# A change to a kernel

A Trainium2 kernel in raw Bass for eight cores. Each change is traced through the code before it is run; then its result is given, and at the end why.

## The inputs

From the reference program:

~~~python
D_MODEL = 1024
BATCH = 4
SEQ = 8192
DEPTH = 1
MEM_LEN = 256
MIX_WIDTH = D_MODEL
ATT_WIDTH = MIX_WIDTH // 2
CONV_WIDTH = MIX_WIDTH - ATT_WIDTH
ATT_HEADS = 4
ATT_HEAD_DIM = ATT_WIDTH // ATT_HEADS
QK_DIM = ATT_HEAD_DIM // 2
QK_TOTAL = ATT_HEADS * 2 * QK_DIM
CONV_GROUPS = 4
CONV_GROUP_DIM = CONV_WIDTH // CONV_GROUPS
CONV_KERNEL = 31
IN_COLS = 2 * QK_TOTAL + ATT_WIDTH + 2 * CONV_WIDTH
MEM_HEADS = 4
MEM_HEAD_DIM = D_MODEL // MEM_HEADS
D_FF = -(-8 * D_MODEL // (3 * 256)) * 256
Q_BLOCK = 128
LN_EPS = 1e-5
DEEPNORM_ALPHA = (2 * DEPTH) ** 0.25
DEEPNORM_BETA = (8 * DEPTH) ** -0.25
def setup_inputs(seed: int = 0) -> dict:
    key = jax.random.key(seed)
    ks = iter(jax.random.split(key, 40))
    def nrm(shape, scale):
        return jax.random.normal(next(ks), shape, jnp.float32) * scale
    def gain(shape):
        return 1.0 + nrm(shape, 0.02)
    L = DEPTH
    d = {}
    d["x"] = nrm((BATCH, SEQ, D_MODEL), 1.0)
    d["mem"] = nrm((BATCH, MEM_LEN, D_MODEL), 1.0)
    d["in_norm_g"] = gain((D_MODEL,))
    d["in_norm_b"] = nrm((D_MODEL,), 0.02)
    d["w_in"] = nrm((L, D_MODEL, IN_COLS), D_MODEL ** -0.5)
    d["lambda_q1"] = nrm((L, QK_DIM), 0.1)
    d["lambda_k1"] = nrm((L, QK_DIM), 0.1)
    d["lambda_q2"] = nrm((L, QK_DIM), 0.1)
    d["lambda_k2"] = nrm((L, QK_DIM), 0.1)
    d["subln_g"] = gain((L, ATT_HEAD_DIM))
    d["conv_w"] = nrm((L, CONV_KERNEL, CONV_WIDTH), CONV_KERNEL ** -0.5)
    d["conv_b"] = nrm((L, CONV_WIDTH), 0.02)
    d["conv_norm_g"] = gain((L, CONV_WIDTH))
    d["conv_norm_b"] = nrm((L, CONV_WIDTH), 0.02)
    d["w_pw"] = nrm((L, CONV_WIDTH, CONV_WIDTH), CONV_WIDTH ** -0.5)
    d["b_pw"] = nrm((L, CONV_WIDTH), 0.02)
    d["w_o"] = nrm((L, MIX_WIDTH, D_MODEL), DEEPNORM_BETA * MIX_WIDTH ** -0.5)
    d["ln1_g"] = gain((L, D_MODEL))
    d["ln1_b"] = nrm((L, D_MODEL), 0.02)
    d["w_q_mem"] = nrm((L, D_MODEL, D_MODEL), D_MODEL ** -0.5)
    d["w_kv_mem"] = nrm((L, D_MODEL, 2 * D_MODEL), D_MODEL ** -0.5)
    d["w_o_mem"] = nrm((L, D_MODEL, D_MODEL), DEEPNORM_BETA * D_MODEL ** -0.5)
    d["ln2_g"] = gain((L, D_MODEL))
    d["ln2_b"] = nrm((L, D_MODEL), 0.02)
    d["w_gate"] = nrm((L, D_MODEL, D_FF), D_MODEL ** -0.5)
    d["w_up"] = nrm((L, D_MODEL, D_FF), D_MODEL ** -0.5)
    d["w_down"] = nrm((L, D_FF, D_MODEL), DEEPNORM_BETA * D_FF ** -0.5)
    d["ln3_g"] = gain((L, D_MODEL))
    d["ln3_b"] = nrm((L, D_MODEL), 0.02)
    return d
~~~

## The kernel

This version passes the check below. Parts that the changes do not touch are left out, as marked.

~~~python
import math
from collections import namedtuple
from contextlib import ExitStack
import numpy as np
import ml_dtypes
import concourse.bass as bass
import concourse.mybir as mybir
from concourse.bass_utils import run_bass_kernel_spmd
F32 = mybir.dt.float32
BF16 = mybir.dt.bfloat16
AF = mybir.ActivationFunctionType
ALU = mybir.AluOpType
# ... lines 13 to 17 left out
NQT = 8
DFF = 2816
NFT = 22
MEM = 256
EPS = 1e-5
# ... lines 23 to 30 left out
C_CB, C_CNG, C_CNB, C_BPW, C_SUB, C_CW = 48, 52, 56, 60, 64, 65
NCOLP = 192
class Sig:
# ... lines 34 to 39 left out
    def mark(self, *key):
        self.n += self.step
        self.val[key] = self.n
        return self.sem, self.step
    def at(self, *key):
        return self.sem, self.val.get(key, 0) if self.filling else self.val[key]
    def now(self):
        return self.sem, self.n
# ... lines 48 to 54 left out
    def wait_ge(self, sem, val):
        if val > self.seen.get(id(sem), 0):
            self.seen[id(sem)] = val
            self.h.wait_ge(sem, val)
# ... lines 59 to 63 left out
    def mark(self):
        return self.off
    def reset(self, m):
        self.off = m
    def alloc(self, shape, dt):
        n = 1
        for s in shape[1:]:
            n *= s
        esz = 2 if dt == BF16 else 4
        size = (n * esz + 63) // 64 * 64
        assert self.off + size <= self.nbytes, ("SBUF arena overflow", self.off, size, self.nbytes)
        v = self.U[0:shape[0], self.off // 2:self.off // 2 + (n * esz) // 2]
        self.off += size
        if dt == F32:
            v = v.bitcast(F32)
        if len(shape) == 3:
            v = v.rearrange("p (a b) -> p a b", a=shape[1])
        elif len(shape) == 4:
            v = v.rearrange("p (a b c) -> p a b c", a=shape[1], b=shape[2])
        return v
UNITS = [(J, hh, G, m) for J in range(NQT) for hh in range(4) for G in range(J + 1) for m in range(8)]
NU = len(UNITS)
# ... lines 86 to 101 left out
def make_plan():
# ... lines 103 to 105 left out
    for J in range(NQT):
        u0, n = FIRST_OF[J, 0], 32 * (J + 1)
        parts = [(kd, a, b, p, np_) for kd, a, b, np_ in pieces_of(J + 1) for p in range(np_)] if J + 1 < NQT else []
        done = 0
# ... lines 110 to 142 left out
def iteration(it):
    m = it if it < NQT else None
    a = it - 1 if it else None
    if a is None:
        front = [("mtp", dt) for dt in range(8)] + [("kc", nt) for nt in range(8)] + [("vc", v) for v in range(4)]
        back = []
    else:
        front = [("fgu", a, ft) for ft in range(NFT)]
        back = [("fd", a, nh, s) for nh in range(2) for s in range(6)]
    out = []
    def fill(q, n):
        for _ in range(n):
            if q:
                out.append(q.pop(0))
    def mix(*s):
        if m is not None:
            out.append(s)
# ... lines 160 to 168 left out
    if a is None:
        fill(front, 8)
    for ct in range(1, 4):
        fill(front, 1)
        mix("glu", m, ct)
# ... lines 174 to 176 left out
    fill(front, 1)
    ffn("r3", a, 2, 3)
    if a:
# ... lines 180 to 191 stand in the diff
    fill(front, 1)
    mix("pw", m)
    fill(front, 1)
    mix("wo", m, 0, 0)
    mix("wo", m, 0, 1)
    fill(front, 2)
    mix("wo", m, 1, 0)
    mix("wo", m, 1, 1)
    for tb in range(4):
        mix("lns", m, 1, tb)
        fill(front, 1)
    for tb in range(4):
# ... lines 204 to 224 left out
    for tb in range(4):
# ... lines 226 to 228 left out
    for tb in range(4):
        mix("z", m, 2, tb)
    fill(back, len(back))
    for tb in range(4):
# ... lines 233 to 236 left out
MSLABS = []
FSLABS = []
# ... lines 239 to 248 left out
NM, NF = 17, 34
# ... lines 250 to 264 left out
def banks_of(s):
    k = s[0]
    if k in ("gluh", "glu"):
        b = 6 if k == "gluh" else 4 + 2 * (s[2] % 2)
        return [b, b + 1]
# ... lines 270 to 276 stand in the diff
        return [4 + s[2] % 4]
    if k == "pw" or k in ("wo", "om") and s[3] == 0:
        return [4, 5, 6, 7]
# ... lines 280 to 295 left out
BANK_PREV = {}
_held = {}
for _s in SCHED:
# ... lines 299 to 314 stand in the diff
    nc = bass.Bass("TRN2", target_bir_lowering=False)
    def din(name, shape, dt=F32):
        return nc.dram_tensor(name, list(shape), dt, kind="ExternalInput").ap()
    xkv = din("xkv", [SEQ, D])
    memd = din("mem", [MEM, D])
    w_in = din("w_in", [D, 2560])
    w_pw = din("w_pw", [512, 512])
    w_o = din("w_o", [D, D])
    w_q_mem = din("w_q_mem", [D, D])
    w_kv_mem = din("w_kv_mem", [D, 2 * D])
    w_o_mem = din("w_o_mem", [D, D])
    w_gate = din("w_gate", [D, DFF])
    w_up = din("w_up", [D, DFF])
    w_down = din("w_down", [DFF, D])
    colp_d = din("colp", [128, NCOLP])
    rowp_d = din("rowp", [8, D])
    lamv_d = din("lamv", [4, 64])
    ident_d = din("ident", [128, 128], BF16)
    dmask_d = din("dmask", [128, 128], BF16)
    kones_d = din("kones", [128, 128], BF16)
# ... lines 335 to 345 stand in the diff
        ARENA_BYTES = 212800
        U = st.enter_context(nc.sbuf_tensor("U", [128, ARENA_BYTES // 2], BF16))
        AR = Arena(U, ARENA_BYTES)
        PSt = [st.enter_context(nc.psum_tensor("PS%d" % i, [128, 1024], F32)) for i in range(4)]
        REG = [PSt[i // 2][:, (i % 2) * 512:(i % 2 + 1) * 512] for i in range(8)]
        def bank_bf(bk):
            return REG[bk].bitcast(BF16)
        colp = AR.alloc([128, NCOLP], F32)
        ident = AR.alloc([128, 128], BF16)
# ... lines 355 to 359 left out
        lamv = AR.alloc([128, 4, 64], F32)
        sc = AR.alloc([128, 16], F32)
        lamt = AR.alloc([128, 2, 64], F32)
        ones_bf = AR.alloc([128, 128], BF16)
# ... lines 364 to 400 left out
        gluT = AR.alloc([128, 4, 4, 160], BF16)
        nb = [AR.alloc([128, 4, 128], BF16) for _ in range(2)]
# ... lines 403 to 405 left out
        siluT = AR.alloc([128, 4, 512], BF16)
        cT = AR.alloc([128, 4, 512], BF16)
# ... lines 408 to 410 left out
        memT = AR.alloc([128, 8, MEM], BF16)
        AR.reset(cmark)
        PTc = [AR.alloc([128, 2, 512], BF16) for _ in range(2)]
# ... lines 414 to 421 stand in the diff
        nmr = AR.alloc([128, 4, 4], F32)
        stc = AR.alloc([128, 4, 6], F32)
        mvc = AR.alloc([128, 4, 4, 2], F32)
        vtc = AR.alloc([128, 4], F32)
# ... lines 426 to 428 left out
        xT = AR.alloc([128, 8, 640], BF16)
        R = [AR.alloc([128, 4, D], F32) for _ in range(2)]
        kcT = AR.alloc([128, 8, MEM], BF16)
# ... lines 432 to 437 stand in the diff
            if k == "gluh":
                return T.dve_glu.at(s[1], "h") if bk == 6 else T.act_glu.at(s[1], "h")
# ... lines 440 to 445 stand in the diff
            if k == "tp":
                return (T.act_tp if s[3] % 2 else T.dve_tp).at(*s[1:4])
            if k == "q":
# ... lines 449 to 493 left out
        def sp_phase_b(h, w):
# ... lines 495 to 505 left out
            def load_att(ck):
                h.dma_start(out=attT, in_=bass.AP(at_d.tensor, ck * 512, [
                    [NOWN, 128], [128 * NOWN, 4], [1, 512]])).then_inc(*T.atin.mark(ck))
            def load_rows(ck, li):
                for rb in range(2):
                    h.dma_start(out=gbt[li % 2][rb], in_=bass.AP(rowp_d.tensor, (2 * li + rb) * D,
                                                                 [[0, 128], [1, D]])).then_inc(
                        *(T.g1 if li % 2 else T.g0).mark(ck, li))
            w.wait_ge(*T.pe_pv.at(LASTU))
# ... lines 515 to 522 stand in the diff
                    if ring == "m" and i + NMS < len(MSLABS):
                        w.wait_ge(*slab_free(s))
                        load_m(i + NMS)
# ... lines 526 to 531 stand in the diff
                    for i in range(NFS):
                        load_f(i)
                    load_rows(0, 0)
                    load_rows(0, 1)
                elif k == "q" and s[2] == 7 and s[1] + 1 < NQT:
                    w.wait_ge(*T.pe_q.at(s[1], 7))
                    load_xT(s[1] + 1)
                elif k == "wo" and s[2:] == (1, 1) and s[1] + 1 < NQT:
                    w.wait_ge(*T.pe_res.at(s[1], 0, 1, 3))
# ... lines 541 to 552 left out
                                    in_=R[s[1] % 2]).then_inc(*T.out.mark(s[1]))
                elif s == ("mtp", 7):
                    w.wait_ge(*T.dve_mem.at("z", 1))
# ... lines 556 to 588 stand in the diff
                    w.wait_ge(*T.pool_ln.now())
                    h.tensor_scalar(out=vtl[:, 0:1], in0=mv[:, li, tb, 1:2], scalar1=EPS, scalar2=1.0, op0=ALU.add,
                                    op1=ALU.mult).then_inc(*T.pool_ln.mark("v", ck, li, tb))
                    w.wait_ge(*T.pool_ln.now())
                    h.tensor_tensor(out=mv[:, li, tb, 1:2], in0=vtl[:, 0:1], in1=mhalf[:, 0:1],
                                    op=ALU.pow).then_inc(*T.pool_ln.mark("rstd", ck, li, tb))
                    if li < 3 and tb % 2:
                        w.wait_ge(*T.pool_ln.now())
                        h.tensor_tensor(out=vtl[:, 1:2], in0=mv[:, li, tb, 0:1], in1=mv[:, li, tb, 1:2],
                                        op=ALU.mult).then_inc(*T.pool_ln.mark("mr", ck, li, tb))
                        w.wait_ge(*T.pool_ln.now())
                        h.tensor_scalar(out=nmr[:, li, tb:tb + 1], in0=vtl[:, 1:2], scalar1=-1.0, scalar2=0.0,
                                        op0=ALU.mult, op1=ALU.add).then_inc(*T.pool_ln.mark("nmr", ck, li, tb))
        def pe_phase_b(h, w, mm):
# ... lines 603 to 606 left out
            def gluh(m):
                w.wait_ge(*T.xtin.at(m))
                for pi, nm in ((0, "val"), (1, "gate")):
                    for ct in range(4):
                        w.wait_ge(*m_in(nm, m, ct // 2))
                        sl = cols256(mslab(nm, m, ct // 2))
                        for dt in range(8):
                            t = mm(REG[6 + pi][:, ct * 128:(ct + 1) * 128], sl[:, dt, (ct % 2) * 128:(ct % 2 + 1) * 128],
                                   xT[:, dt, 512:640], dt == 0, dt == 7)
                t.then_inc(*T.pe_glu.mark(m, "h"))
            def glu(m, ct):
                b = 4 + 2 * (ct % 2)
                for pi, nm in ((0, "val"), (1, "gate")):
                    w.wait_ge(*m_in(nm, m, ct // 2))
                    sl = cols256(mslab(nm, m, ct // 2))
                    for dt in range(8):
                        t = mm(REG[b + pi], sl[:, dt, (ct % 2) * 128:(ct % 2 + 1) * 128], xT[:, dt, 0:512], dt == 0,
# ... lines 624 to 644 stand in the diff
                w.wait_ge(*m_in("pw", m, 0))
                sl = rows512(mslab("pw", m, 0))
                for nt in range(4):
                    for ct in range(4):
                        w.wait_ge(*T.act_cn.at(m, ct))
                        t = mm(REG[4 + nt], sl[:, ct, nt * 128:(nt + 1) * 128], siluT[:, ct, :], ct == 0, ct == 3)
                    t.then_inc(*T.pe_pw.mark(m, nt))
            def out_proj(nm, m, li, nh, half):
                w.wait_ge(*m_in(nm, m, 2 * nh + half))
                sl = rows512(mslab(nm, m, 2 * nh + half))
                for tb in range(4):
# ... lines 656 to 666 left out
                    if half:
                        t.then_inc(*T.pe_res.mark(m, li, nh, tb))
                    elif tb == 3:
                        t.then_inc(*T.pe_half.mark(m, li, nh))
            def tp(ck, li, dt):
# ... lines 672 to 675 left out
                t.then_inc(*T.pe_tp.mark(ck, li, dt))
# ... lines 677 to 714 left out
            def fd(a, nh, s):
# ... lines 716 to 718 left out
                for tb in range(4):
# ... lines 720 to 723 left out
                    if s == 5:
                        t.then_inc(*T.pe_res.mark(a, 2, nh, tb))
                    elif tb == 3:
                        t.then_inc(*T.pe_fd.mark(a, nh, s))
            def mtp(dt):
# ... lines 729 to 732 left out
                t.then_inc(*T.pe_mem.mark("tp", dt))
            def kc(nt):
                w.wait_ge(*T.kvin.at("all"))
# ... lines 736 to 739 left out
                t.then_inc(*T.pe_mem.mark("kc", nt))
            def vcp(v):
# ... lines 742 to 745 left out
                t.then_inc(*T.pe_mem.mark("vc", v))
            w.wait_ge(*T.act_p.at(LASTU))
            w.wait_ge(*T.dve_oc.at(4 * NQT - 1, 2))
            w.wait_ge(*T.dve_ev.at("ft", NQT - 1, 3))
            for s in SCHED:
                k = s[0]
                take(s)
                if k == "gluh":
                    gluh(s[1])
                elif k == "glu":
# ... lines 756 to 761 stand in the diff
                    pw(s[1])
                elif k == "wo":
                    out_proj("wo", s[1], 0, s[2], s[3])
# ... lines 765 to 786 left out
        def act_phase_b(h, w):
            for s in SCHED:
                k = s[0]
# ... lines 790 to 796 stand in the diff
                    w.wait_ge(*T.pe_glu.at(m, ct))
                    if ct:
                        w.wait_ge(*(T.dve_glu.at(m, ct - 2) if ct > 1 else T.dve_glu.at(m, "h")))
                    elif m:
# ... lines 801 to 810 stand in the diff
                    m = s[1]
                    for nt in range(4):
                        w.wait_ge(*T.pe_pw.at(m, nt))
                        h.activation(out=cT[:, nt, :], in_=REG[4 + nt], func=AF.Identity,
                                     bias=colp[:, C_BPW + nt:C_BPW + nt + 1], scale=1.0).then_inc(
                            *T.act_pw.mark(m, nt))
                elif k == "z" and s[3] % 2:
                    ck, li, tb = s[1:4]
                    w.wait_ge(*T.pool_ln.at("nmr", ck, li, tb))
                    w.wait_ge(*zb_free(ck, li))
                    h.activation(out=zb[:, tb, :], in_=R[ck % 2][:, tb, :], func=AF.Identity,
                                 bias=nmr[:, li, tb:tb + 1], scale=mv[:, li, tb, 1:2]).then_inc(
                        *T.act_ln.mark("z", ck, li, tb))
                elif k == "tp" and s[3] % 2:
                    ck, li, dt = s[1:4]
                    w.wait_ge(*T.pe_tp.at(ck, li, dt))
                    g, b = (C_G1, C_B1) if li == 1 else (C_G2, C_B2)
                    h.activation(out=(xT[:, dt, 0:512] if li == 1 else xT2[:, dt, :]),
                                 in_=bank_bf(4 + dt % 4)[:, 0:512], func=AF.Identity,
                                 bias=colp[:, b + dt:b + dt + 1], scale=colp[:, g + dt:g + dt + 1]).then_inc(
                        *T.act_tp.mark(ck, li, dt))
                elif k == "q":
                    m, nt = s[1:3]
                    w.wait_ge(*T.pe_q.at(m, nt))
                    h.activation(out=qcT[:, nt, :], in_=REG[4 + nt % 4], func=AF.Identity,
                                 scale=1.0 / 16.0).then_inc(*T.act_q.mark(m, nt))
# ... lines 837 to 843 left out
                elif k == "den":
# ... lines 845 to 850 left out
                    h.activation(out=rinv, in_=REG[6], func=AF.Ln).then_inc(*T.act_ca.mark("ln", m, hh))
                    w.wait_ge(*T.act_ca.now())
                    h.activation(out=rinv, in_=rinv, func=AF.Exp, scale=-1.0).then_inc(*T.act_ca.mark("ri", m, hh))
                elif k == "fgu":
# ... lines 855 to 858 left out
                    h.activation(out=sg[ft % 2], in_=REG[2 * (ft % 2)], func=AF.Silu).then_inc(
                        *T.act_ffn.mark(a, ft))
                elif k == "kc":
                    nt = s[1]
                    w.wait_ge(*T.pe_mem.at("kc", nt))
                    h.activation(out=kcT[:, nt, :], in_=REG[2 + nt % 2][:, 0:MEM], func=AF.Copy).then_inc(
# ... lines 865 to 869 left out
        def dve_phase_b(h, w):
            def residual(ck, li, nh, bank0):
                for tb in range(4):
                    w.wait_ge(*T.pe_res.at(ck, li, nh, tb))
                    w.wait_ge(*T.dve_r3.at(ck, li, tb))
                    rv = R[ck % 2][:, tb, nh * 512:(nh + 1) * 512]
                    h.scalar_tensor_tensor(out=rv, in0=rv, scalar=ALPHA, in1=REG[bank0 + tb], op0=ALU.mult,
                                           op1=ALU.add).then_inc(*T.dve_res.mark(ck, li, nh, tb))
            def lns(ck, li, tb):
                w.wait_ge(*T.dve_res.now())
                w.wait_ge(*T.dve_ln.now())
                for half in range(2):
                    h.bn_stats(out=stt[:, tb, half, :], in_=R[ck % 2][:, tb, half * 512:(half + 1) * 512]).then_inc(
                        *T.dve_ln.mark("st", ck, li, tb, half))
                w.wait_ge(*T.dve_ln.now())
# ... lines 885 to 887 left out
            def r3(ck, li, tb):
# ... lines 889 to 893 left out
                else:
                    mu, rs = mv[:, li, tb, 0:1], mv[:, li, tb, 1:2]
                    w.wait_ge(*T.pool_ln.at("rstd", ck, li, tb))
                    if li < 3:
                        w.wait_ge(*(T.act_ln if tb % 2 else T.dve_ln).at("z", ck, li, tb))
                w.wait_ge(*(T.g1 if li % 2 else T.g0).at(ck, li))
                h.scalar_tensor_tensor(out=rv, in0=rv, scalar=mu, in1=gbt[li % 2][0], op0=ALU.subtract,
                                       op1=ALU.mult).then_inc(*T.dve_r3.mark("g", ck, li, tb))
                w.wait_ge(*T.dve_r3.now())
# ... lines 903 to 917 stand in the diff
                    w.wait_ge(*T.xmem.at("mem"))
                    w.wait_ge(*T.pe_pv.at(LASTU))
                    for j in range(2):
                        h.tensor_copy(out=zb[:, j, :], in_=R[1][:, j, :]).then_inc(*T.dve_mem.mark("z", j))
                elif k == "mtp":
                    w.wait_ge(*T.pe_mem.at("tp", s[1]))
                    h.tensor_copy(out=memT[:, s[1], :], in_=bank_bf(s[1] % 2)[:, 0:256]).then_inc(
                        *T.dve_mem.mark("memT", s[1]))
                elif k == "vc":
                    v = s[1]
                    w.wait_ge(*T.pe_mem.at("vc", v))
                    h.tensor_copy(out=vc[:, v % 2, (v // 2) * 512:(v // 2 + 1) * 512], in_=REG[2 + v % 2]).then_inc(
                        *T.dve_mem.mark("vc", v))
                elif k == "gluh":
                    m = s[1]
                    w.wait_ge(*T.act_glu.at(m, "h"))
                    if m:
                        w.wait_ge(*T.pe_res.at(m - 1, 1, 1, 3))
                    h.scalar_tensor_tensor(out=gluT.rearrange("p a b c -> p (a b) c")[:, :, 0:32],
                                           in0=tg[0].rearrange("p (a b) -> p a b", b=32), scalar=1.0,
                                           in1=REG[6].rearrange("p (a b) -> p a b", b=32),
                                           op0=ALU.add, op1=ALU.mult).then_inc(*T.dve_glu.mark(m, "h"))
                    if m == 0:
                        w.wait_ge(*T.dve_glu.now())
                        h.tensor_scalar(out=gluT[:, :, 0, 0:32], in0=gluT[:, :, 0, 0:32], scalar1=hmask[:, 0:1],
                                        scalar2=None, op0=ALU.mult).then_inc(*T.dve_glu.mark("done", m))
                    else:
                        T.dve_glu.val["done", m] = T.dve_glu.n
                elif k == "glu":
                    m, ct = s[1:3]
                    w.wait_ge(*T.act_glu.at(m, ct))
                    h.scalar_tensor_tensor(out=gluT[:, ct, :, 32:160],
# ... lines 950 to 961 stand in the diff
                        t = h.bn_aggr(out=mvc[:, ct, tb, :], in_=stc[:, tb, :])
                    t.then_inc(*T.dve_cn.mark("mv", m, ct))
                elif k == "cx":
                    m, ct = s[1:3]
                    g = 4 * m + ct - 2
                    if g >= 0:
# ... lines 968 to 974 stand in the diff
                elif k in ("wo", "om") and s[3]:
                    residual(s[1], 0 if k == "wo" else 1, s[2], 4)
                elif k == "fd" and s[3] == 5:
# ... lines 978 to 980 left out
                elif k == "z" and s[3] % 2 == 0:
                    ck, li, tb = s[1:4]
                    w.wait_ge(*T.pool_ln.at("rstd", ck, li, tb))
                    w.wait_ge(*zb_free(ck, li))
                    h.tensor_scalar(out=zb[:, tb, :], in0=R[ck % 2][:, tb, :], scalar1=mv[:, li, tb, 0:1],
                                    scalar2=mv[:, li, tb, 1:2], op0=ALU.subtract, op1=ALU.mult).then_inc(
                        *T.dve_ln.mark("z", ck, li, tb))
                elif k == "tp" and s[3] % 2 == 0:
                    ck, li, dt = s[1:4]
                    w.wait_ge(*T.pe_tp.at(ck, li, dt))
                    g, b = (C_G1, C_B1) if li == 1 else (C_G2, C_B2)
                    h.tensor_scalar(out=(xT[:, dt, 0:512] if li == 1 else xT2[:, dt, :]),
                                    in0=bank_bf(4 + dt % 4)[:, 0:512], scalar1=colp[:, g + dt:g + dt + 1],
                                    scalar2=colp[:, b + dt:b + dt + 1], op0=ALU.mult, op1=ALU.add).then_inc(
# ... lines 995 to 997 left out
                elif k in ("den", "pv1"):
# ... lines 999 to 1002 left out
                    h.tensor_tensor(out=caT[:, nt, :], in0=REG[6 if k == "pv1" else 7], in1=rinv,
                                    op=ALU.mult).then_inc(*T.dve_ca.mark(m, nt))
                elif k == "fgu":
# ... lines 1006 to 1008 left out
                    h.tensor_tensor(out=hT[:, ft, :], in0=sg[ft % 2], in1=REG[2 * (ft % 2) + 1],
                                    op=ALU.mult).then_inc(*T.dve_ffn.mark(a, ft))
# ... lines 1011 to 1014 left out
        LASTU = NU - 1
        def sp_program(h):
            w = Waits(h)
            h.dma_start(out=colp, in_=colp_d).then_inc(*T.const.mark("colp"))
            h.dma_start(out=ident, in_=ident_d).then_inc(*T.const.mark("ident"))
# ... lines 1020 to 1025 left out
            h.dma_start(out=lamv, in_=bass.AP(lamv_d.tensor, 0, [[0, 128], [64, 4], [1, 64]])).then_inc(
# ... lines 1027 to 1049 left out
            for u in range(-1, NU + 1):
                if u == LAST_OF[NQT - 1, 2] + 1:
                    w.wait_ge(*T.pe_piece.at("q", NQT - 1, 3))
                    w.wait_ge(*T.xsp.at(2 * NQT - 1))
# ... lines 1054 to 1059 left out
                    w.wait_ge(*T.pe_qk.at(LAST_OF[NQT - 1, 2]))
                    w.wait_ge(*T.wcast.at("all"))
# ... lines 1062 to 1073 left out
        def pool_program(h):
            w = Waits(h)
            h.memset(mhalf, -0.5).then_inc(*T.pool_init.mark("half"))
# ... lines 1077 to 1079 left out
            def rstd(s):
# ... lines 1081 to 1083 left out
                w.wait_ge(*T.pool_rs.now())
                h.tensor_scalar(out=vtmp[:, 0:1], in0=lnA[:, b, 1:2], scalar1=EPS, scalar2=1.0, op0=ALU.add,
                                op1=ALU.mult).then_inc(*T.pool_rs.mark("v", s))
                w.wait_ge(*T.pool_rs.now())
                h.tensor_tensor(out=lnA[:, b, 1:2], in0=vtmp[:, 0:1], in1=mhalf[:, 0:1], op=ALU.pow).then_inc(
                    *T.pool_rs.mark(s))
            def fin(J, hh):
                w.wait_ge(*T.dve_fin.at("ss", J, hh))
                w.wait_ge(*T.pool_fin.now())
                h.tensor_tensor(out=fg[:, 0, :], in0=frc[:, 0:8:2], in1=frc[:, 0:8:2], op=ALU.mult).then_inc(
                    *T.pool_fin.mark("a", J, hh))
                w.wait_ge(*T.pool_fin.now())
# ... lines 1096 to 1106 left out
            def cast(i):
                if i < NM:
                    nm, _, n = MSLABS[i]
                    dst = wsm_d[i]
                else:
                    nm, _, n = FSLABS[i - NM]
# ... lines 1113 to 1149 left out
        def pe_program(h):
            w = Waits(h)
            def mm(out, lhsT, rhs, start, stop):
                return h.matmul(out, lhsT=lhsT, rhs=rhs, start=start, stop=stop, skip_group_check=True)
# ... lines 1154 to 1233 left out
        def dve_phase_a(h, w):
# ... lines 1235 to 1298 left out
            def fill(u):
                for kd, a, b, p, n in PLAN[u]:
                    if p < n - 1:
                        continue
                    evac(kd, a, b)
                    if a + 1 < 2 * NQT and kd == "k":
                        s = 4 * (a + 1)
                        if b == 0:
                            ln_stats(s)
                        elif b == 1:
                            ln_stats(s + 1)
                            ln_apply(s)
                        elif b == 2:
                            ln_apply(s + 1)
                            ln_stats(s + 2)
                        else:
                            ln_stats(s + 3)
                            ln_apply(s + 2)
                    elif a + 1 < 2 * NQT and kd == "v" and b == 0:
                        ln_apply(4 * (a + 1) + 3)
# ... lines 1319 to 1341 left out
            def squares(J, hh):
                w.wait_ge(*T.dve_fin.now())
                h.tensor_tensor(out=Osq, in0=ft32, in1=ft32, op=ALU.mult).then_inc(*T.dve_fin.mark("sq", J, hh))
                w.wait_ge(*T.dve_fin.now())
                h.reduce_sum(out=fss, in_=Osq, axis=AX.X).then_inc(*T.dve_fin.mark("ss", J, hh))
            def scale(J, hh):
                w.wait_ge(*T.pool_fin.at(J, hh))
                if (J, hh) != (0, 0):
                    w.wait_ge(*T.pe_piece.at("ft", *((J, hh - 1) if hh else (J - 1, 3))))
# ... lines 1351 to 1353 left out
                t.then_inc(*T.dve_fin.mark("b", J, hh))
# ... lines 1355 to 1374 left out
        def act_phase_a(h, w):
            w.wait_ge(*T.dve_init.at("lsum"))
            h.activation(out=sc[:, 3:5], in_=sc[:, 1:3], func=AF.Exp).then_inc(*T.act_init.mark("lamexp"))
            w.wait_ge(*T.const.at("all"))
            for u in range(NU):
# ... lines 1380 to 1382 left out
                w.wait_ge(*T.pe_qk.at(u))
                if u >= 3:
                    w.wait_ge(*T.pe_pv.at(u - 3))
                h.activation(out=Pt[u % 3][:, :, q0:512],
                             in_=PSt[u % 2].rearrange("p (a b) -> p a b", a=2)[:, :, q0:512],
                             func=AF.Exp, bias=btab[:, bcol:bcol + 1], scale=1.0).then_inc(*T.act_p.mark(u))
# ... lines 1389 to 1403 left out
        def _(h):
            pe_program(h)
        @block.scalar
        def _(h):
            act_program(h)
        @block.vector
        def _(h):
            dve_program(h)
        @block.gpsimd
        def _(h):
            pool_program(h)
        @block.sync
        def _(h):
# ... lines 1417 to 1419 left out
def _consts(parity):
    bf = ml_dtypes.bfloat16
    ident = np.eye(128, dtype=np.float32).astype(bf)
# ... lines 1423 to 1441 left out
    return dict(ident=ident, dmask=dmask, kones=kones.astype(bf), qrows=qrows.reshape(128, -1).astype(bf),
                btab=bt.reshape(128, -1), hmask=hmask)
def kernel(x, mem, in_norm_g, in_norm_b, w_in, lambda_q1, lambda_k1, lambda_q2, lambda_k2,
# ... lines 1445 to 1451 left out
    colp = np.zeros((128, NCOLP), f32)
    colp[:, C_G0:C_G0 + 8] = colv(in_norm_g, 8)
    colp[:, C_B0:C_B0 + 8] = colv(in_norm_b, 8)
    colp[:, C_G1:C_G1 + 8] = colv(ln1_g[0], 8)
    colp[:, C_B1:C_B1 + 8] = colv(ln1_b[0], 8)
    colp[:, C_G2:C_G2 + 8] = colv(ln2_g[0], 8)
    colp[:, C_B2:C_B2 + 8] = colv(ln2_b[0], 8)
    colp[:, C_CB:C_CB + 4] = colv(conv_b[0], 4)
    colp[:, C_CNG:C_CNG + 4] = colv(conv_norm_g[0], 4)
    colp[:, C_CNB:C_CNB + 4] = colv(conv_norm_b[0], 4)
    colp[:, C_BPW:C_BPW + 4] = colv(b_pw[0], 4)
# ... lines 1463 to 1468 stand in the diff
    shared = dict(
        w_in=np.ascontiguousarray(np.asarray(w_in, f32)[0]), w_pw=np.ascontiguousarray(np.asarray(w_pw, f32)[0]),
        w_o=np.ascontiguousarray(np.asarray(w_o, f32)[0]), w_q_mem=np.ascontiguousarray(np.asarray(w_q_mem, f32)[0]),
        w_kv_mem=np.ascontiguousarray(np.asarray(w_kv_mem, f32)[0]),
# ... lines 1473 to 1479 stand in the diff
        xb = x[b].reshape(NBLK, 128, D)
        xp = np.zeros((NQT, 2, 4, 128, D), f32)
        for jb in range(32):
# ... lines 1483 to 1487 left out
        m.update(xkv=xp.reshape(SEQ, D),
# ... lines 1489 to 1497 left out
    for core in range(8):
# ... lines 1499 to 1501 left out
~~~

## The check

Each version is built for the chip and then run in the instruction-level simulator with its race detector on. The run must end, and the outputs must be finite and agree with the reference within bounds. A version can fail by a data race, a semaphore race, a deadlock, NaN or inf, wrong values, a read of memory that it has not written, or a refusal by the build. The simulator fills memory that was never written with NaN and refuses most reads of bytes that still belong to an earlier tile. The race detector takes semaphore waits and drains, with what follows from them, as order. Queue order serves between TensorE's matmuls and transposes, except in the row-tile case below; on another engine it does not order a compute instruction's write after an earlier compute instruction's read, whatever the distance. It also counts as data races, when nothing orders them, two engines on one PSUM bank and 32-partition quadrant, reads included; two matmuls from different row tiles of one tiling mode into one bank and quadrant; and two Pool instructions in which different Q7 cores both read or both write the same 16 partitions, the cores being counted from each operand's start partition. A wait on an engine's compute instruction covers its earlier compute instructions. Most reads of SBUF or PSUM bytes last written under another tensor's name are refused, padding included.

## Change 1, to the kernel above

~~~diff
--- before.py
+++ after.py
@@ -180,12 +180,12 @@
         out.append(("r3", a - 1, 3, 3))
     for ct in range(4):
         mix("conv", m, ct)
-        mix("cn", m, ct)
         fill(front, 1)
+        mix("cT", m, ct)
         if ct:
             mix("ct", m, ct - 1)
+        fill(front, 1)
         mix("cx", m, ct)
-        fill(front, 1)
     mix("ct", m, 3)
     for tb in range(4):
         mix("r3", m, 0, tb)
@@ -270,7 +270,9 @@
     if k == "conv":
         return [4 + s[2] % 2]
     if k == "ct":
-        return [6 + s[2] % 2]
+        return [7]
+    if k == "cT":
+        return [6]
     if k == "tp":
         return [4 + s[3] % 4]
     if k == "q":
@@ -299,16 +301,15 @@
     for _bk in banks_of(_s):
         BANK_PREV[_s, _bk] = _held.get(_bk)
         _held[_bk] = _s
-NDG = 62
 DMA_SIGS = ("const", "wk_in", "wv_in", "wq_in", "x0", "x1", "xsp", "at0", "at1", "xmem", "xin0", "xin1", "xtin", "atin",
-            "wcast", "kvin", "cbin", "m0", "m1", "m2", "m3", "f0", "f1", "f2", "f3", "g0", "g1", "out")
-PE_SIGS = ("pe_piece", "pe_qk", "pe_pv", "pe_mem", "pe_tp", "pe_glu", "pe_conv", "pe_ct", "pe_pw", "pe_res", "pe_half",
+            "wcast", "kvin", "cwin", "glw0", "glw1", "xc0", "xc1", "m0", "m1", "m2", "m3", "f0", "f1", "f2", "f3", "g0", "g1", "out")
+PE_SIGS = ("pe_piece", "pe_qk", "pe_pv", "pe_mem", "pe_tp", "pe_glu", "pe_conv", "pe_cT", "pe_ct", "pe_pw", "pe_res", "pe_half",
            "pe_fd", "pe_q", "pe_ca", "pe_gu")
 ACT_SIGS = ("act_init", "act_p", "act_mem", "act_ln", "act_tp", "act_glu", "act_cn", "act_pw", "act_q", "act_pc",
             "act_ca", "act_ffn")
 DVE_SIGS = ("dve_init", "dve_lnA", "dve_ev", "dve_oc", "dve_fin", "dve_mem", "dve_ln", "dve_tp", "dve_r3", "dve_glu",
             "dve_cn", "dve_res", "dve_ca", "dve_ffn")
-POOL_SIGS = ("pool_init", "pool_rs", "pool_fin", "pool_dg", "pool_cn", "pool_ln")
+POOL_SIGS = ("pool_init", "pool_rs", "pool_fin", "pool_cn", "pool_ln")
 SIG_NAMES = DMA_SIGS + PE_SIGS + ACT_SIGS + DVE_SIGS + POOL_SIGS
 Sigs = namedtuple("Sigs", SIG_NAMES)
 def build_program():
@@ -335,11 +336,13 @@
     qrows_d = din("qrows", [128, QTERM * 512], BF16)
     btab_d = din("btab", [128, 4 * NBT])
     hmask_d = din("hmask", [128, 1])
-    cbrow_d = din("cbrow", [1, 512])
+    id4_d = din("id4", [128, 32], BF16)
+    colw_d = din("colw", [128, 128])
     y = nc.dram_tensor("y", [NOWN, D], F32, kind="ExternalOutput").ap()
     xs_d = nc.dram_tensor("xs", [NQT, 128, 8, 512], BF16).ap()
     xh_d = nc.dram_tensor("xhs", [NQT, 128, 8, 128], BF16).ap()
     at_d = nc.dram_tensor("ats", [4, 128, NOWN], BF16).ap()
+    gl_d = nc.dram_tensor("gls", [512 * 640 + 8], BF16).ap()
     wsm_d = nc.dram_tensor("wsm", [NM, 128, 2048], BF16).ap()
     wsf_d = nc.dram_tensor("wsf", [NF, 128, 2048], BF16).ap()
     with ExitStack() as st:
@@ -414,8 +417,8 @@
         tg = [AR.alloc([128, 512], F32) for _ in range(2)]
         rinv = AR.alloc([128, 512], F32)
         sg = [AR.alloc([128, 512], F32) for _ in range(2)]
-        Dg = AR.alloc([128, NDG, 128], BF16)
-        cbr = AR.alloc([128, 512], BF16)
+        Xc = [AR.alloc([128, 4, 640], BF16) for _ in range(2)]
+        y32 = [AR.alloc([128, 512], F32) for _ in range(2)]
         vc = AR.alloc([128, 2, D], BF16)
         stt = AR.alloc([128, 4, 2, 6], F32)
         mv = AR.alloc([128, 4, 4, 2], F32)
@@ -432,6 +435,10 @@
         assert AR.off <= pmark2
         AR.reset(pmark2)
         xT2 = AR.alloc([128, 8, 512], BF16)
+        Wc = AR.alloc([128, 128, 32], BF16)
+        id4 = AR.alloc([128, 32], BF16)
+        colw = AR.alloc([128, 128], F32)
+        id32 = AR.alloc([128, 128], F32)
         T = Sigs(*[Sig(st.enter_context(nc.semaphore("s_" + n)), 16 if n in DMA_SIGS else 1) for n in SIG_NAMES])
         def bank_clear(s, bk):
             k = s[0]
@@ -440,6 +447,8 @@
             if k == "glu":
                 return (T.act_glu if bk % 2 else T.dve_glu).at(s[1], s[2])
             if k == "conv":
+                return T.act_cn.at("y32", s[1], s[2])
+            if k == "cT":
                 return T.dve_cn.at("n", s[1], s[2])
             if k == "ct":
                 return T.act_cn.at(s[1], s[2])
@@ -515,8 +524,18 @@
             w.wait_ge(*T.at0.at(4 * NQT - 2))
             w.wait_ge(*T.at1.at(4 * NQT - 1))
             load_att(0)
-            for p in (0, 32):
-                h.dma_start(out=tg[0][p:p + 1, :], in_=cbrow_d).then_inc(*T.cbin.mark("all"))
+            h.dma_start(out=id4, in_=id4_d).then_inc(*T.cwin.mark("id4"))
+            h.dma_start(out=colw, in_=colw_d).then_inc(*T.cwin.mark("all"))
+            def spread(m, ct):
+                w.wait_ge(*(T.glw1 if ct % 2 else T.glw0).at(m, ct))
+                g = 4 * m + ct
+                if g > 1:
+                    w.wait_ge(*T.pe_conv.at((g - 2) // 4, (g - 2) % 4))
+                else:
+                    w.wait_ge(*T.dve_init.at("xc"))
+                for j in range(4):
+                    h.dma_start(out=Xc[ct % 2][32 * j:32 * j + 32], in_=bass.AP(gl_d.tensor, ct * 128 * 640 + j, [
+                        [640, 32], [32 * 640, 4], [1, 640]])).then_inc(*(T.xc1 if ct % 2 else T.xc0).mark(m, ct))
             for s in SCHED:
                 k = s[0]
                 for ring, i in slabs_ended(s):
@@ -526,6 +545,18 @@
                     elif ring == "f" and i + NFS < len(FSLABS):
                         w.wait_ge(*slab_free(s))
                         load_f(i + NFS)
+                if k == "glu":
+                    m, ct = s[1:3]
+                    w.wait_ge(*T.dve_glu.at("done", m))
+                    w.wait_ge(*T.dve_glu.at(m, ct))
+                    if m:
+                        w.wait_ge(*(T.xc1 if ct % 2 else T.xc0).at(m - 1, ct))
+                    h.dma_start(out=bass.AP(gl_d.tensor, ct * 128 * 640, [[640, 128], [1, 640]]),
+                                in_=gluT[:, ct].rearrange("p a b -> p (a b)")).then_inc(*(T.glw1 if ct % 2 else T.glw0).mark(m, ct))
+                    if ct in (1, 2):
+                        spread(m, ct - 1)
+                elif k == "conv" and s[2] < 2:
+                    spread(s[1], s[2] + 2)
                 if s == ("vc", 3):
                     w.wait_ge(*T.pe_mem.at("vc", 3))
                     w.wait_ge(*T.wcast.at("all"))
@@ -556,33 +587,17 @@
                     load_x(1)
             w.wait_ge(*T.out.at(NQT - 1))
         def pool_phase_b(h, w):
-            def diagonals(g, part):
-                ct = g % 4
-                for t in range(8 * part, min(8 * part + 8, 31)):
-                    o = h.tensor_scalar(out=Dg[:, (g % 2) * 31 + t, :], in0=ident,
-                                        scalar1=colp[:, C_CW + ct * 31 + t:C_CW + ct * 31 + t + 1], scalar2=0.0,
-                                        op0=ALU.mult, op1=ALU.add)
-                o.then_inc(*T.pool_dg.mark(g, part))
-            w.wait_ge(*T.pe_pv.at(LASTU))
-            for g in range(2):
-                for part in range(4):
-                    diagonals(g, part)
             for s in SCHED:
                 k = s[0]
-                if k == "cn":
+                if k == "cT":
                     m, ct = s[1:3]
                     w.wait_ge(*T.dve_cn.at("mv", m, ct))
                     w.wait_ge(*T.pool_cn.now())
-                    h.tensor_scalar(out=vtc, in0=mvc[:, ct, :, 1], scalar1=4.0 * EPS, scalar2=1.0, op0=ALU.add,
+                    h.tensor_scalar(out=vtc, in0=mvc[:, ct, :, 1], scalar1=EPS, scalar2=1.0, op0=ALU.add,
                                     op1=ALU.mult).then_inc(*T.pool_cn.mark("v", m, ct))
                     w.wait_ge(*T.pool_cn.now())
                     h.tensor_tensor(out=mvc[:, ct, :, 1], in0=vtc, in1=mhalf, op=ALU.pow).then_inc(
                         *T.pool_cn.mark(m, ct))
-                    g = 4 * m + ct + 2
-                    if g < 4 * NQT:
-                        w.wait_ge(*T.pe_conv.at(m, ct))
-                        for part in range(4):
-                            diagonals(g, part)
                 elif k == "lns":
                     ck, li, tb = s[1:4]
                     w.wait_ge(*T.dve_ln.at("mv", ck, li, tb))
@@ -624,21 +639,26 @@
                                dt == 7)
                 t.then_inc(*T.pe_glu.mark(m, ct))
             def conv(m, ct):
-                g = 4 * m + ct
-                w.wait_ge(*T.dve_glu.at("done", m))
-                w.wait_ge(*T.dve_glu.at(m, ct))
-                w.wait_ge(*T.dve_init.at("cb"))
+                w.wait_ge(*(T.xc1 if ct % 2 else T.xc0).at(m, ct))
+                w.wait_ge(*T.dve_init.at("wc"))
+                for t4 in range(8):
+                    for gi in range(4):
+                        t = mm(REG[4 + ct % 2][32 * gi:32 * gi + 32, :].rearrange("p (a b) -> p a b", a=4),
+                               Wc[:, (4 * ct + gi) * 8 + t4, :],
+                               Xc[ct % 2][:, gi, :].rearrange("p (a b) -> p a b", a=4)[:, :, 2 + 4 * t4:130 + 4 * t4],
+                               t4 == 0, t4 == 7)
+                t.then_inc(*T.pe_conv.mark(m, ct))
+            def conv_tokens(m, ct):
+                w.wait_ge(*T.act_cn.at("y32", m, ct))
+                w.wait_ge(*T.dve_init.at("id32"))
                 for tb in range(4):
-                    o = REG[4 + ct % 2][:, tb * 128:(tb + 1) * 128]
-                    mm(o, ones_bf, cbr[:, ct * 128:(ct + 1) * 128], True, False)
-                    for t in range(31):
-                        w.wait_ge(*T.pool_dg.at(g, t // 8))
-                        o2 = mm(o, gluT[:, ct, tb, 2 + t:2 + t + 128], Dg[:, (g % 2) * 31 + t, :], False, t == 30)
-                o2.then_inc(*T.pe_conv.mark(m, ct))
+                    t = h.transpose(out=REG[6][:, tb * 128:(tb + 1) * 128], in_=y32[ct % 2][:, tb * 128:(tb + 1) * 128],
+                                    identity=id32)
+                t.then_inc(*T.pe_cT.mark(m, ct))
             def conv_T(m, ct):
                 w.wait_ge(*T.dve_cn.at("n", m, ct))
                 for tb in range(4):
-                    t = h.transpose(out=bank_bf(6 + ct % 2)[:, tb * 128:(tb + 1) * 128], in_=nb[ct % 2][:, tb, :],
+                    t = h.transpose(out=bank_bf(7)[:, tb * 128:(tb + 1) * 128], in_=nb[ct % 2][:, tb, :],
                                     identity=ident)
                 t.then_inc(*T.pe_ct.mark(m, ct))
             def pw(m):
@@ -756,6 +776,8 @@
                     glu(s[1], s[2])
                 elif k == "conv":
                     conv(s[1], s[2])
+                elif k == "cT":
+                    conv_tokens(s[1], s[2])
                 elif k == "ct":
                     conv_T(s[1], s[2])
                 elif k == "pw":
@@ -790,7 +812,8 @@
                 if k == "gluh":
                     m = s[1]
                     w.wait_ge(*T.pe_glu.at(m, "h"))
-                    w.wait_ge(*(T.dve_glu.at(m - 1, 3) if m else T.dve_init.at("cb")))
+                    if m:
+                        w.wait_ge(*T.dve_glu.at(m - 1, 3))
                     h.activation(out=tg[0], in_=REG[7], func=AF.Tanh, scale=0.5).then_inc(*T.act_glu.mark(m, "h"))
                 elif k == "glu":
                     m, ct = s[1:3]
@@ -801,10 +824,18 @@
                         w.wait_ge(*T.dve_glu.at(m - 1, 2))
                     h.activation(out=tg[(ct + 1) % 2], in_=REG[5 + 2 * (ct % 2)], func=AF.Tanh, scale=0.5).then_inc(
                         *T.act_glu.mark(m, ct))
+                elif k == "conv":
+                    m, ct = s[1:3]
+                    w.wait_ge(*T.pe_conv.at(m, ct))
+                    if 4 * m + ct > 1:
+                        w.wait_ge(*T.pe_cT.at(m if ct > 1 else m - 1, (ct + 2) % 4))
+                    h.activation(out=y32[ct % 2], in_=REG[4 + ct % 2], func=AF.Identity,
+                                 bias=colp[:, C_CB + ct:C_CB + ct + 1], scale=0.5).then_inc(
+                        *T.act_cn.mark("y32", m, ct))
                 elif k == "ct":
                     m, ct = s[1:3]
                     w.wait_ge(*T.pe_ct.at(m, ct))
-                    h.activation(out=siluT[:, ct, :], in_=bank_bf(6 + ct % 2)[:, 0:512], func=AF.Silu,
+                    h.activation(out=siluT[:, ct, :], in_=bank_bf(7)[:, 0:512], func=AF.Silu,
                                  bias=colp[:, C_CNB + ct:C_CNB + ct + 1],
                                  scale=colp[:, C_CNG + ct:C_CNG + ct + 1]).then_inc(*T.act_cn.mark(m, ct))
                 elif k == "pw":
@@ -903,15 +934,14 @@
                 h.scalar_tensor_tensor(out=rv, in0=rv, scalar=rs, in1=gbt[li % 2][1], op0=ALU.mult,
                                        op1=ALU.add).then_inc(*T.dve_r3.mark(ck, li, tb))
             w.wait_ge(*T.pe_pv.at(LASTU))
-            w.wait_ge(*T.cbin.at("all"))
-            h.memset(cbr, 0.0).then_inc(*T.dve_init.mark("cb0"))
-            w.wait_ge(*T.dve_init.now())
-            for p in (0, 32):
-                h.tensor_scalar(out=cbr[p:p + 1, :], in0=tg[0][p:p + 1, :], scalar1=2.0, scalar2=None,
-                                op0=ALU.mult).then_inc(*T.dve_init.mark("cb1", p))
-            w.wait_ge(*T.dve_init.now())
-            h.scalar_tensor_tensor(out=cbr[32:33, :], in0=tg[0][32:33, :], scalar=2.0, in1=cbr[32:33, :], op0=ALU.mult,
-                                   op1=ALU.subtract).then_inc(*T.dve_init.mark("cb"))
+            w.wait_ge(*T.cwin.at("all"))
+            w.wait_ge(*T.dve_fin.now())
+            for b in range(2):
+                h.memset(Xc[b], 0.0).then_inc(*T.dve_init.mark("xc"))
+            h.tensor_copy(out=id32, in_=ident).then_inc(*T.dve_init.mark("id32"))
+            h.tensor_tensor(out=Wc, in0=colw.unsqueeze(2).broadcast_to([128, 128, 32]),
+                            in1=id4.unsqueeze(1).broadcast_to([128, 128, 32]), op=ALU.mult).then_inc(
+                *T.dve_init.mark("wc"))
             for s in SCHED:
                 k = s[0]
                 if k == "mz":
@@ -950,12 +980,12 @@
                                            in0=tg[(ct + 1) % 2].rearrange("p (a b) -> p a b", a=4), scalar=1.0,
                                            in1=REG[4 + 2 * (ct % 2)].rearrange("p (a b) -> p a b", a=4),
                                            op0=ALU.add, op1=ALU.mult).then_inc(*T.dve_glu.mark(m, ct))
-                elif k == "cn":
+                elif k == "cT":
                     m, ct = s[1:3]
-                    w.wait_ge(*T.pe_conv.at(m, ct))
+                    w.wait_ge(*T.pe_cT.at(m, ct))
                     w.wait_ge(*T.dve_cn.now())
                     for tb in range(4):
-                        h.bn_stats(out=stc[:, tb, :], in_=REG[4 + ct % 2][:, tb * 128:(tb + 1) * 128]).then_inc(
+                        h.bn_stats(out=stc[:, tb, :], in_=REG[6][:, tb * 128:(tb + 1) * 128]).then_inc(
                             *T.dve_cn.mark("st", m, ct, tb))
                     w.wait_ge(*T.dve_cn.now())
                     for tb in range(4):
@@ -968,7 +998,7 @@
                         w.wait_ge(*T.pe_ct.at(g // 4, g % 4))
                     w.wait_ge(*T.pool_cn.at(m, ct))
                     for tb in range(4):
-                        t = h.tensor_scalar(out=nb[ct % 2][:, tb, :], in0=REG[4 + ct % 2][:, tb * 128:(tb + 1) * 128],
+                        t = h.tensor_scalar(out=nb[ct % 2][:, tb, :], in0=REG[6][:, tb * 128:(tb + 1) * 128],
                                             scalar1=mvc[:, ct, tb, 0:1], scalar2=mvc[:, ct, tb, 1:2],
                                             op0=ALU.subtract, op1=ALU.mult)
                     t.then_inc(*T.dve_cn.mark("n", m, ct))
@@ -1463,6 +1493,10 @@
     colp[:, C_SUB] = np.asarray(subln_g[0], f32)
     cw = np.asarray(conv_w[0], f32)
     colp[:, C_CW:C_CW + 124] = cw.reshape(31, 4, 128).transpose(2, 1, 0).reshape(128, 124)
+    cw32 = np.zeros((32, 512), f32)
+    cw32[:31] = cw
+    colw = np.ascontiguousarray(cw32.reshape(8, 4, 16, 32).transpose(1, 3, 2, 0).reshape(128, 128))
+    id4 = np.tile(np.eye(32, dtype=f32), (4, 1)).astype(ml_dtypes.bfloat16)
     rowp = np.stack([np.asarray(v, f32).reshape(D) for v in
                      (in_norm_g, in_norm_b, ln1_g[0], ln1_b[0], ln2_g[0], ln2_b[0], ln3_g[0], ln3_b[0])])
     lamv = np.stack([np.asarray(v, f32).reshape(64) for v in (lambda_q1, lambda_k1, lambda_q2, lambda_k2)])
@@ -1473,7 +1507,7 @@
         w_o_mem=np.ascontiguousarray(np.asarray(w_o_mem, f32)[0]),
         w_gate=np.ascontiguousarray(np.asarray(w_gate, f32)[0]), w_up=np.ascontiguousarray(np.asarray(w_up, f32)[0]),
         w_down=np.ascontiguousarray(np.asarray(w_down, f32)[0]),
-        colp=colp, rowp=np.ascontiguousarray(rowp), cbrow=np.asarray(conv_b[0], f32).reshape(1, 512), lamv=np.ascontiguousarray(lamv))
+        colp=colp, rowp=np.ascontiguousarray(rowp), id4=id4, colw=colw, lamv=np.ascontiguousarray(lamv))
     in_maps = []
     for core in range(8):
         b, par = core // 2, core % 2
~~~

### Trace

1. Hunks in order.
 - `iteration`: `cn` leaves, `cT` enters between `conv` and `ct`, and fills move.
 - `banks_of`: `ct` uses bank 7, `cT` bank 6, `conv` still 4 + ct%2.
 - Signals: `cbin` and `pool_dg` go; `cwin`, `glw0/1`, `xc0/1`, `pe_cT` come.
 - DRAM: `id4_d`, `colw_d`, and scratch `gl_d` of 512*640+8 bf16.
 - SBUF: `Dg`, `cbr` out; `Xc`, `y32`, `Wc`, `id4`, `colw`, `id32` in.
 - `bank_clear`: `conv` cleared by ACT's y32, `cT` by DVE's `n`.
 - SP: loads of `id4`/`colw`, `spread`, and a store of `gluT[:, ct]` to `gl_d` at each `glu`.
 - Pool: diagonals dropped; EPS loses its factor 4.
 - PE: conv becomes 8 steps x 4 column groups; `conv_tokens` added; `conv_T` on bank 7.
 - ACT: `tg[0]` wait altered, y32 evacuation added, SiLU reads bank 7.
 - DVE: Xc memset, `id32`, `Wc`; statistics and normalisation read bank 6.
 - Host: `cw32`, `colw`, `id4` built.

2. Schedule and banks. For ct=0..3 the order is conv, cT, ct-1, cx. Bank 6 is written by cT(ct), read by the DVE statistics and by cx, and cleared by `T.dve_cn.at("n", m, ct)`, marked after the four `tensor_scalar`. Bank 7 is written by ct and cleared by `T.act_cn.at(m, ct)`. Within ACT the `act_cn` marks are issued in schedule order: y32(0), y32(1), silu(0), and so on. No two engines share a bank without the wait. Closed.

3. Space in the main area. Removed: Dg 62*128*2 = 15872 and cbr 1024, together 16896. Added: Xc 2*5120 = 10240 and y32 2*2048 = 4096, together 14336. That area shrinks by 2560. After xT2: Wc 8192, id4 64, colw 512, id32 512, together 9280 more. The allocations that fix `pmark2` are left out, so that total cannot be formed.

4. Operand legality. The conv matmul has K=128, M=32, output partitions 32gi..32gi+31, N=4*128=512 in one bank. By the Trainium skill's PSUM page the zero region is bank times the quadrants written, so each gi's `t4 == 0` clears only its own quadrant; the four interleaved groups do not disturb one another. All use the same full row span, so they are not different row tiles. The transpose of fp32 y32 against fp32 id32 into fp32 REG[6] keeps its dtype. Closed.

5. Arithmetic. Xc partition 32j+c, group gi, column x holds channel ct*128+32gi+c at position x+j. Step t4 reads columns 2+4*t4 onward in each 160-wide block, giving position 2+(4*t4+j)+token: tap 4*t4+j. `colw` reshapes cw32 as (t4, j, g, c), then transposes to (j, c, g, t4), and `Wc` index (4*ct+gi)*8+t4 matches. The glu is stored doubled; `scale=0.5` restores it, the bias enters unscaled, and EPS without the 4 agrees. Values close apart from the edge of the rows.

6. Do the spread's reads stay inside the block they wait for? `bass.AP(gl_d.tensor, ct * 128 * 640 + j, [[640, 32], [32 * 640, 4], [1, 640]])` at c=31, gi=3 ends at ct*81920 + 127*640 + j + 639 = (ct+1)*81920 + j - 1. For j=1, 2, 3 it reads 1, 2 and 3 elements of block ct+1. For ct=0, j=1 that is element 81920, the first element of block 1.

7. What orders those reads after the store of block 1? At `("glu", 0, 1)` SP executes the store to `ct * 128 * 640` = 81920, incrementing `glw1`, and then `if ct in (1, 2): spread(m, ct - 1)`, that is spread(0, 0). Its waits are `(T.glw1 if ct % 2 else T.glw0).at(m, ct)`, here glw0 of the store of block 0, and, as g=0, `T.dve_init.at("xc")`. Neither includes glw1. The wait on glw0 covers the store of block 0, not the later store of block 1. So the store writing 81920..163839 and the j=1..3 loads reading 81920..81922 are both in flight.

8. Could sharing the SP queue order them? The Trainium skill's DMA page says that a DMA reading what an earlier DMA writes can see stale data even on one engine and queue, and that the completion semaphore is the only order. The check names semaphore waits and drains, with what follows from them, as order, and here none covers the store of block 1 before this read. The overlap is therefore an unordered write and read in DRAM, on every schedule.

9. Other trips. spread(0,1) waits glw1 for block 1 while reading 163840..163842, just stored by the block 2 DMA under glw0: the same fault. spread(0,2), at conv 0, waits glw0 of block 2 and pe_conv(0,0), and reads the head of block 3, whose store increments glw1 to its second value; that is not awaited until spread(0,3). In a middle trip, m=4, the order of stores is the same and the fault repeats. The reverse direction, store(m, ct+1) after spread(m-1, ct), is closed because SP has already waited `xc` of (m-1, ct) at store(m, ct).

10. Are the stray elements harmless in value? For t4=7 the matmul reads columns up to 30+127=157 in the last block, which is column 637; with j=3 that is position 640, the next row. The tap is 31 with weight 0, so finite data adds nothing. For ct=3, gi=3, c=31 it is gl_d[327680], in the 8 padding elements that no printed line stores. That is unwritten DRAM, NaN in the simulator, and 0 times NaN is NaN. A second fault, met later, at spread(0,3).

11. Reuse and hangs. spread(m,ct) for g>1 waits pe_conv of g-2 before overwriting Xc[ct%2]; spread(m,2), at conv 0, needs only conv(m,0), whose Xc load was issued at glu 1. y32[ct%2] is rewritten after pe_cT of g-2. Each semaphore of the glw and xc pairs has one group in flight: store 2 on glw0 follows spread(m,0), which waited store 0. No cycle and no semaphore race here.

12. Setup. `id4` and `colw` arrive under `cwin`, which DVE awaits before `Wc`; `id32` and `Wc` are awaited through `dve_init`. The two Xc memsets precede the loads by `dve_init.at("xc")`. The phase A tenants of the region after xT2 are in lines left out.

13. Weighing. The earliest and certain fault is the first spread at m=0, ct=0: three of its loads touch the first elements of block 1 while the store of block 1 is in flight with nothing between. The unwritten tail comes three spreads later. The forecast is a data race in `gl_d`, with NaN or an unwritten read as the next candidate.

Verdict before the run: it fails with a data race (chance of passing: 5 in 100).

### Result

The version failed with a data race.

~~~text
RaceCondition: Single-core race (core 0)
READ(gls) without proper synchronization with prior op WRITE(gls) that updates s_glw1 to 16, but this READ only waited on s_glw1 >= 0. Both are SDMA packets (numbered per (queue, engine) ring, over the whole run, in the order their producers registered them): prior is packets on HWDGE queue of SP (qSPDynamicHW) engines 0,1,2,3,4,5,6,7,8,9,10,11,12,13,14,15 (#135 on engine 0); current is packets on HWDGE queue of SP (qSPDynamicHW) engines 0,1,2,3,4,5,6,7,8,9,10,11,12,13,14,15 (#137 on engine 0): the two DMAs spray these bytes over their engines differently (or the simulator does not know which  [cut]
Prior Instruction I-38086 :  SP DMACopy out=[dt.bfloat16@gls_set+81920:[[640, 128], [1, 640]]] in=[dt.bfloat16@U_set+46240:[[106400, 128], [1, 640]]] queue=qSPDynamicHW mode=Copy oob_is_err=True cce_op=AluOpType.bypass single_packet=False ant_dge_precooked=True  update:S[s_glw1]+=16
Current Instruction I-38090 :  SP DMACopy out=[dt.bfloat16@U_set+3465760:[[106400, 32], [640, 4], [1, 640]]] in=[dt.bfloat16@gls_set+1:[[640, 32], [20480, 4], [1, 640]]] queue=qSPDynamicHW mode=Copy oob_is_err=True cce_op=AluOpType.bypass single_packet=False ant_dge_precooked=True  update:S[s_xc0]+=16
~~~

## Trying a fix

Steps 6 and 7 found it: I-38086 stores block 1 at `gls_set+81920`, raising `s_glw1` to 16; I-38090 is spread(0, 0)'s j=1 load from `gls_set+1`, with `s_glw1` waited only to 0. The message is cut. Trimming each row by j also cures step 10's tail.

~~~diff
--- before.py
+++ after.py
@@ -535,6 +535,6 @@
                     w.wait_ge(*T.dve_init.at("xc"))
                 for j in range(4):
-                    h.dma_start(out=Xc[ct % 2][32 * j:32 * j + 32], in_=bass.AP(gl_d.tensor, ct * 128 * 640 + j, [
-                        [640, 32], [32 * 640, 4], [1, 640]])).then_inc(*(T.xc1 if ct % 2 else T.xc0).mark(m, ct))
+                    h.dma_start(out=Xc[ct % 2][32 * j:32 * j + 32, :, 0:640 - j], in_=bass.AP(gl_d.tensor, ct * 128 * 640 + j, [
+                        [640, 32], [32 * 640, 4], [1, 640 - j]])).then_inc(*(T.xc1 if ct % 2 else T.xc0).mark(m, ct))
             for s in SCHED:
                 k = s[0]
~~~

Every load now ends at (ct+1)*81920 - 1, inside the block its wait covers, and the padding is never read. Only column 637 at j=3 is both unloaded and used; it keeps the zero of the `Xc` memset and meets tap 31, whose weight is 0. Semaphore counts and space stay. The remaining risk is a fault hidden behind this one, in bank 6, `y32` or the phase A tenants of left-out lines. Chance of passing: 82 in 100.

The patched version passed the check.

The pass confirms that no fault was hidden behind this one, in bank 6, `y32` or the phase A tenants, as far as the simulator reaches; the patched version was not run on a chip. The patch cures the fault by removing the overlap and adds no wait. It gives up no part of the change, and the one loop serves all four blocks. The 8 padding elements of `gl_d` stay, unread.

## Why change 1 failed

The Trainium skill's DMA page gives the rule: sharing a queue does not order a DMA read after a DMA write; only the completion semaphore does. Before the change there was no DRAM copy: PE read `gluT` in SBUF, behind `T.dve_glu.at("done", m)` and `T.dve_glu.at(m, ct)`.

On a chip the race is real, but only column 637 of j = 3 is consumed, under tap 31, whose weight is 0. Finite stale data adds nothing; at m = 0 old DRAM could hold NaN bits. Harm is therefore unclear, not run.

The trace in hindsight. The forecast was right. Steps 6 to 8 decided it: the end address (ct+1)\*81920 + j - 1, the missing `glw1` wait, and the rule against relying on the queue.

The result confirms the first pair, block 1's store against the j = 1 load. The failing run stopped before the later overlaps of step 9 and before the second fault of step 10, element 327680 beyond every printed store. The patched version has neither, since its loads stop at the end of each block, the last at 327679.

Step 3 left the total space open, and step 12 the earlier tenants after xT2, both on left-out lines. The build went through, and the patched version keeps the same SBUF allocations and passed.

To carry over. When a DMA reads DRAM scratch rows at a shifted start, compute the last element of the last row for each shift, and check that the store of every block it reaches has been awaited; where it reaches past the block awaited, either shorten the load or also await the store of the next block. An element that no store writes can only be left out of the load or be written first.
